# A change to a kernel

A Trainium2 kernel in raw Bass. Each change is traced through the code before it is run; then its result is given, and at the end why.

## The inputs

From the reference program:

~~~python
D_MODEL = 1024
BATCH = 1
SEQ = 1024
DEPTH = 1
DEC_BATCH = 8
DEC_SEQ = 4
PAST_LEN = 4096
PAGE_SIZE = 128
EPS = 1e-6
M_HEADS = 4
M_HD = 128
M_DIM = M_HEADS * M_HD
M_CONV = 4
M_CHUNK = 64
N_HEADS = 8
N_KV = 2
N_HPG = N_HEADS // N_KV
N_HD = 64
N_DIM = N_HEADS * N_HD
CMP_BLK = 32
SEL_BLK = 64
TOPK = 16
WINDOW = 512
SEL_QBLK = 64
WIN_QBLK = 128
FORCE_SCORE = 1e4
NB = 32
MAX_DIST = 1024
MEM_LEN = 256
X_HEADS = 4
X_HD = D_MODEL // X_HEADS
D_FF = 2816
F_CONV = 3
IN_SIZES = (M_DIM, M_DIM, M_HEADS, M_HEADS, M_DIM, N_DIM, 2 * N_KV * N_HD, 2 * N_KV * N_HD, 2 * N_KV * N_HD, 3 * N_HEADS, D_MODEL, D_MODEL)
IN_DIM = 3 * M_DIM + 2 * M_HEADS + N_DIM + 6 * N_KV * N_HD + 3 * N_HEADS + 2 * D_MODEL
kernel_name = 'hybrid_mlstm_nsa_decoder_step'
~~~

The reference program's inputs, by name, type and shape:

~~~text
x_prompt: float32 [1, 1024, 1024]
x_sample: float32 [8, 4, 1024]
mem_prompt: float32 [1, 256, 1024]
cache_nsa_kv: float32 [1, 320, 128, 4, 2, 64]
cache_win_kv: float32 [1, 8, 512, 2, 2, 64]
state_mlstm_C: float32 [1, 8, 4, 128, 128]
state_mlstm_n: float32 [1, 8, 4, 128]
state_mlstm_m: float32 [1, 8, 4]
state_mlstm_conv: float32 [1, 8, 3, 512]
state_ffn_conv: float32 [1, 8, 2, 2816]
cache_mem_kv: float32 [1, 8, 256, 2, 4, 256]
page_table: int32 [8, 32]
rel_bias: float32 [32, 8]
norms: float32 [1, 6, 1024]
w_in: float32 [1, 1024, 4896]
m_gate_b: float32 [1, 2, 4]
m_conv_w: float32 [1, 4, 512]
m_conv_b: float32 [1, 512]
m_wq: float32 [1, 4, 128, 128]
m_wk: float32 [1, 4, 128, 128]
m_norm: float32 [1, 4, 128]
cmp_w1: float32 [1, 2, 2048, 64]
cmp_w2: float32 [1, 2, 64, 64]
cmp_pe: float32 [1, 2, 32, 64]
w_up_m: float32 [1, 512, 1024]
w_up_n: float32 [1, 512, 1024]
w_out: float32 [1, 1024, 1024]
x_wq: float32 [1, 1024, 1024]
x_wkv: float32 [1, 1024, 2048]
x_wo: float32 [1, 1024, 1024]
f_wu: float32 [1, 1024, 2816]
f_wg: float32 [1, 1024, 2816]
f_wd: float32 [1, 2816, 1024]
f_conv_w: float32 [1, 3, 2816]
f_conv_b: float32 [1, 2816]
~~~

## The kernel

This version passes the check below. Parts that the changes do not touch are left out, as marked.

~~~python
from contextlib import ExitStack, contextmanager
import concourse.bass as bass
import numpy as np
from concourse import mybir
F32 = mybir.dt.float32
I32 = mybir.dt.int32
F32R = mybir.dt.float32r
ACT = mybir.ActivationFunctionType
ALU = mybir.AluOpType
AX = mybir.AxisListType
ds = bass.ds
P = 128
D = 1024
KD = D // P
TP = 1024
NTILE = TP // P
NSEQ, TS = 8, 4
NS = NSEQ * TS
T = TP + NS
# ... lines 20 to 22 left out
MH, MD = 4, 128
NH, HD = 8, 64
NPAIR = NH // 2
CB = 32
SB = 64
TOPK = 16
WIN = 512
PAST, PAGE = 4096, 128
NPAGE = PAST // PAGE
NBUCKET, MAX_DIST = 32, 1024
MEM = 256
# ... lines 34 to 58 left out
class Chain:
    def __init__(self, eng, sem, base=0):
        self.eng, self.sem, self.base, self.n = eng, sem, base, 0
    def link(self, ins):
        self.n += 1
        ins.then_inc(self.sem, 1)
        self.eng.wait_ge(self.sem, self.base + self.n)
# ... lines 66 to 73 left out
def clear_runs(nc, used):
    numbers = sorted(s.num for s in used)
    first = [n for n in numbers if n - 1 not in numbers]
    last = [n for n in numbers if n + 1 not in numbers]
# ... lines 78 to 96 left out
def front(nc, A, K, consts, gains, pages, x, high, low, wlow, extra, ring, tokm, tokn, zm, zn, zhalf, hm, cw, gb, sm, psum):
    PASSES = ((0, 512), (512, 512), (1024, TOKW - 1024))
# ... lines 99 to 111 left out
    with stage(nc, "front") as (ctx, sem):
# ... lines 113 to 121 left out
        S = {m: sem(m) for m in names}
# ... lines 123 to 126 left out
        def wait_unit_done(eng, u):
            p, k = divmod(u, KD)
            if k < KD - 1:
                eng.wait_ge(S["unit_done"], (KD - 1) * p + k + 1)
            else:
                eng.wait_ge(S["tile_ready"], n * (p + 1))
        @block.sync
        def _(sp):
            def load_unit(u):
# ... lines 136 to 138 left out
                c, width = PASSES[p]
                sp.dma_start(raw[:, u % 4, 0:width], A["w_tok"][:, k, c:c + width]).then_inc(raw_loaded[u % 4], 16)
# ... lines 141 to 167 left out
        def _(pe):
# ... lines 169 to 188 left out
            def token_group(p, q):
                tiles = GROUPS[p][q]
                last_group = q == len(GROUPS[p]) - 1
                width = PASSES[p][1]
                for k in range(KD):
# ... lines 194 to 202 left out
                    for t in tiles:
# ... lines 204 to 208 left out
                        last = split_product(nc, psum[0:m, s % 7, 0:width], (high[:, k, tok], low[:, k, tok]),
                                             (w[:, 0, 0:width], w[:, 1, 0:width]), k == 0, k == KD - 1)
# ... lines 211 to 239 left out
        def _(act):
            def unit_high(u):
# ... lines 242 to 245 left out
                width = PASSES[p][1]
                nc.scalar.activation(half(u)[:, 0, 0:width], raw[:, u % 4, 0:width], ACT.Copy).then_inc(S["w_high"], 1)
            def drain(s):
                p, t = divmod(s, n)
                m, width = size(t), PASSES[p][1]
                act.wait_ge(S["tile_ready"], s + 1)
                x = psum[0:m, s % 7, 0:width]
# ... lines 253 to 263 left out
            def chunk_high(j):
                if j == 0:
                    act.wait_ge(S["spilled"], 16 * KD)
                elif j == 1:
# ... lines 268 to 276 left out
            act.dma_start(pages[:, :], A["page_table"]).then_inc(S["pages_loaded"], 16)
# ... lines 278 to 332 left out
        def _(ve):
            def unit_low(u):
                width = PASSES[u // KD][1]
                ve.wait_ge(S["w_high"], u + 1)
                h = half(u)
                low_part(nc.vector, h[:, 1, 0:width], raw[:, u % 4, 0:width], h[:, 0, 0:width]).then_inc(S["w_low"], 1)
# ... lines 339 to 409 left out
def mlstm(nc, A, O, K, N, zm, hm, cw, wqk, tokm, tokn, sm, pages, psum):
    lf, b, a = sm["lf"], sm["b"], sm["a"]
    n = NTILE + 1
    R = NTILE * MH
    with stage(nc, "mlstm") as (ctx, sem):
        sb = lambda n, s: ctx.enter_context(nc.sbuf_tensor(n, s, F32))
        qT, kt = sb("qT", [P, MH, TP]), sb("kt", [P, NTILE, MH, MD])
        assert nc.sbuf_base == N["kv_at"] + 4 * NPAGE * 2 * PAGE
# ... lines 418 to 423 left out
        rows = sb("rows", [R, 2, 64 + P])
# ... lines 425 to 429 left out
        names = ("loaded", "conv_kept", "staged", "conv_steps", "conv_ready", "silu_done", "steps", "cum_ready",
                 "og_scaled", "ones_set", "q_ready", "k_ready", "q_copied", "k_copied", "kt_ready", "kt_copied",
                 "rows_ready", "run_steps", "m1_ready", "m1_copied", "last_ready", "carried", "mct_ready", "mrows_ready",
                 "ex_ready", "weights_ready", "mb_ready", "dec_ready", "exp_done", "score_ready", "weighted", "kw_ready", "update_ready",
                 "inter_ready", "intra_ready", "C_ready", "num_ready", "ss_ready", "tail", "square_ready", "root_ready",
                 "scaled", "turned", "h_stored", "C_turned", "finished", "stored")
        S = {n: sem(n) for n in names}
# ... lines 437 to 440 left out
        va = lambda i, h: tokm[:, i, C_V + h * (MD + 1):C_V + (h + 1) * (MD + 1)]
        chunks = lambda v: v.rearrange("p (i h) -> p i h", h=MH)
# ... lines 443 to 454 stand in the diff
            sp.dma_start(mnorm[:, :, :], A["m_norm"].partition_broadcast(P)).then_inc(S["loaded"], 16)
            sp.dma_start(O["p_mconv"], zm[:, :, TP - 3:TP]).then_inc(S["conv_kept"], 16)
            sp.dma_start(N["w1"][:, :, :, :], A["cmp_w1"]).then_inc(N["w1_ahead"], 16)
            sp.wait_ge(S["staged"], 4)
# ... lines 459 to 465 stand in the diff
            sp.dma_start(O["p_m"], mc[0:1, NTILE, :]).then_inc(S["stored"], 16)
            sp.wait_ge(S["stored"], 64)
        @block.gpsimd
        def _(pool):
            ones = tokm[:, 0:NTILE, C_V:C_V + MH * (MD + 1)].rearrange("p t (h v) -> p t h v", h=MH)[:, :, :, MD]
            nc.gpsimd.memset(ones, 1.0).then_inc(S["ones_set"], 1)
            pool.wait_ge(S["loaded"], 32)
            def weigh_keys(i):
# ... lines 474 to 478 left out
                nc.gpsimd.tensor_tensor(kw[:, i % 2, :, :], kt[:, i, :, :], w, ALU.mult).then_inc(S["kw_ready"], 1)
# ... lines 480 to 482 left out
            weigh_keys(0)
            for i in range(1, NTILE):
# ... lines 485 to 491 stand in the diff
                for j, (ready, copied) in enumerate((("q_ready", "q_copied"), ("k_ready", "k_copied"))):
                    if h:
# ... lines 494 to 506 left out
            def spread_maxima(i):
# ... lines 508 to 510 left out
                for h in range(MH):
                    r = MH * i + h
                    last = nc.tensor.matmul(psum[:, 0, h * P:(h + 1) * P], K["ident"][0:R, r:r + 1].to_broadcast([R, P]), rows[:, 1, 64:64 + P],
# ... lines 514 to 522 left out
            def update(i):
                pe.wait_ge(S["kw_ready"], i + 1)
# ... lines 525 to 529 left out
            def from_state(i):
                pe.wait_ge(S["C_ready"], i + 1)
                if i:
                    pe.wait_ge(S["num_ready"], i)
                for h in range(MH):
                    last = nc.tensor.matmul(wide(4)[:, h, :], qT[:, h, i * P:(i + 1) * P], C[:, h, :], start=True, stop=True)
                last.then_inc(S["inter_ready"], 1)
# ... lines 537 to 558 left out
            nc.tensor.transpose(psum[:, GATE, 256:256 + R], rows[:, 0, 64:64 + P], K["ident"][0:R, 0:R]).then_inc(S["m1_ready"], 1)
# ... lines 560 to 562 left out
            nc.tensor.matmul(psum[:, GATE, 320:320 + R], K["last"][:, :], m1[:, :], start=True, stop=True)
            nc.tensor.matmul(psum[:, GATE, 320 + R:320 + 2 * R], K["last"][:, :], b[:, 0:NTILE, :].rearrange("p t h -> p (t h)"),
                             start=True, stop=True).then_inc(S["last_ready"], 1)
# ... lines 566 to 573 left out
            for i in range(NTILE):
# ... lines 575 to 578 left out
                from_state(i)
# ... lines 580 to 593 left out
        def _(act):
# ... lines 595 to 605 left out
            def exponents(i):
                act.wait_ge(S["dec_ready"], i + 1)
                for h in range(MH):
                    ins = nc.scalar.activation(dec[:, i % 2, h, :], dec[:, i % 2, h, :], ACT.Exp, bias=a[:, i, h:h + 1])
# ... lines 610 to 644 left out
        def _(ve):
            ch, conv, run, tail = (Chain(ve, S[k]) for k in ("steps", "conv_steps", "run_steps", "tail"))
            def convolve_sample():
# ... lines 648 to 650 left out
                ve.wait_ge(S["loaded"], 32)
# ... lines 652 to 690 left out
            nc.vector.memset(rows[:, :, 0:64], NEG)
# ... lines 692 to 696 left out
            run.link(nc.vector.tensor_copy(rows[:, 0, 64:64 + P], psum[0:R, GATE, P:2 * P]))
            for j in range(7):
                src, dst = rows[:, j % 2, :], rows[:, 1 - j % 2, :]
                d = 1 << j
                run.link(nc.vector.tensor_tensor(dst[:, 64:64 + P], src[:, 64:64 + P], src[:, 64 - d:64 - d + P], ALU.max))
            run.link(nc.vector.tensor_copy(rows[:, 0, 64:64 + P], rows[:, 1, 64:64 + P]))
# ... lines 703 to 714 left out
            nc.vector.tensor_tensor(rows[:, 1, 64:64 + P], rows[:, 0, 64:64 + P], psum[0:R, GATE, 384:384 + P], ALU.max).then_inc(S["mrows_ready"], 1)
# ... lines 716 to 754 left out
            fin.link(nc.vector.memset(sq[:, 0, 0:1], 0.0))
BRANCHES = CMP, SEL, SLIDE = range(3)
# ... lines 757 to 766 stand in the diff
def block_views(t):
    kc = NCMP + P
    return {"kcmp": t[:, 0:NCMP], "vcmp": t[:, NCMP:kc], "kc": t[:, kc:kc + NSEQ * P].rearrange("p (n b) -> p n b", n=NSEQ),
# ... lines 770 to 775 stand in the diff
        def sb(n, shape):
            nonlocal top
# ... lines 778 to 780 left out
        kv_in = [N["kv"], sb("kv1", [P, NPAGE, 2 * PAGE])]
        NPR = TP // 2
# ... lines 783 to 789 left out
        w1, C = N["w1"], N["C"]
        w2, pb = dead("w2", [P, 2, P]), dead("pb", [P, 8])
        pairs = dead("pairs", [P, 2, 2, NPR + CB // 2])
        act_out, act_own = dead("act", [P, 2, 2, P]), dead("act_own", [P, 2, NCMP])
# ... lines 794 to 808 left out
        names = ("w_loaded", "pe_loaded", "vec_loaded", "small_loaded", "turned_pairs", "own1_ready",
                 "bias_ready", "own_act", "own2_ready", "vec_ready", "vec_copied", "layer1_ready", "act_ready", "layer2_ready", "copied",
                 "qk_ready", "qk_copied", "diag_a_ready", "arow_ready", "steps", "diag_m_ready", "mrow_ready", "last_ready",
                 "exponents_ready", "exps_ready", "differences_ready", "scores_ready", "q_read", "weighted_ready", "intra_ready",
                 "inter_ready", "inter_copied", "inter_turned", "scale_ready", "scale_spread", "masked_ready", "update_ready",
                 "updated", "norm_ready", "num_read", "square_ready", "root_ready", "gated_ready", "turned", "stored", "strip_loaded")
        S = {n: sem(n) for n in names}
        loaded = [sem(f"loaded{b}") for b in range(2)]
        loaded_soft = [N["soft"][f"c{b}"] for b in range(2)]
        block = ctx.enter_context(nc.Block())
        last = NTILE
# ... lines 820 to 826 left out
        SP_N, POOL_N, ACT_N = 12, 11, 9
        def load(eng, n, first, count, done):
            for some in (range(first, first + count),):
                page = [eng.value_load(pages[0:1, n * NPAGE + e:n * NPAGE + e + 1], min_val=0, max_val=N["n_pool"] - 1) for e in some]
                if n >= 2:
                    eng.wait_ge(S["layer1_ready"], 2 * (n - 1))
                for e, g in zip(some, page):
                    eng.dma_start(kv_in[n % 2][:, e, :], A["pool"][ds(g, 1), :, 0:2 * PAGE].rearrange("a p x -> (a p) x")
                                  ).then_inc(done[n % 2], 16)
        def loads_before(n):
            return sum(1 for m in range(1, n + 1) if m % 2 == n % 2)
        def turn_pairs(copy, kv):
            for g in range(2):
                for odd in range(2):
                    copy(pairs[odd * HD:(odd + 1) * HD, kv, g, 0:NPR],
                         zn[g * HD:(g + 1) * HD, Q_KCMP - 4 + kv, odd:TP:2]).then_inc(S["turned_pairs"], 1)
        @block.sync
        def _(sp):
            sp.dma_start(w2[:, :, :], A["cmp_w2"]).then_inc(S["w_loaded"], 16)
            sp.dma_start(rel[:, :], A["rel"]).then_inc(S["vec_loaded"], 16)
            load(sp, 1, 0, SP_N // 2, loaded)
# ... lines 848 to 860 stand in the diff
            sp.dma_start(O["s_C"], C[:, :, :, :]).then_inc(S["stored"], 16)
            sp.wait_ge(S["norm_ready"], 1)
# ... lines 863 to 866 left out
        def _(pool):
            for n in range(1, NSEQ):
                load(pool, n, SP_N + ACT_N, POOL_N, loaded_soft)
        @block.tensor
        def _(pe):
# ... lines 872 to 879 left out
            def spread_row(x, ready, done):
                pe.wait_ge(S[ready], 1)
                nc.tensor.matmul(psum[0:NS, 6, 0:MH * NS], ones[0:NS, 0:NS], tmp[:, :, :].rearrange("p h t -> p (h t)"),
                                 start=True, stop=True).then_inc(S[done], 1)
            def bias_part(q):
# ... lines 885 to 887 left out
                    pe.wait_ge(S["vec_copied"], q)
                nc.tensor.matmul(psum[0:NH, 2, 0:BP], rel[:, :], onehot[:, q * BP:(q + 1) * BP], start=True, stop=True
# ... lines 890 to 899 stand in the diff
                pe.wait_ge(S["vec_copied"], 4)
                pe.wait_ge(S["w_loaded"], 16)
                nc.tensor.matmul(psum[:, 2, 0:NCMP], w2[:, 0, :], act_own[:, 0, :], start=True, stop=True)
                for r in range(0, P, NCMP):
                    mm = nc.tensor.matmul(psum[r:r + NCMP, 2, P:2 * P], act_own[:, 1, :], w2[:, 1, :], start=True, stop=True)
# ... lines 905 to 921 stand in the diff
                    pe.wait_ge(S["copied"], n + 1)
                else:
                    pe.wait_ge(S["copied"], 1)
                nc.tensor.matmul(psum[:, 2, 0:NB], w2[:, 0, :], act_out[:, n % 2, 0, :], start=True, stop=True)
                nc.tensor.matmul(psum[:, 2, P:2 * P], act_out[:, n % 2, 1, :], w2[:, 1, :], start=True, stop=True
                                 ).then_inc(S["layer2_ready"], 1)
            def scores():
                pe.wait_ge(S["qk_copied"], 2)
# ... lines 930 to 935 left out
            def from_state(heads):
                pe.wait_ge(N["C_ahead"], 16)
                for h in heads:
                    for q in range(NSEQ):
                        c = slice(h * NS + q * TS, h * NS + (q + 1) * TS)
                        mm = nc.tensor.matmul(psum[:, 7, c], C[:, q, h, :], qT[:, h, q * TS:(q + 1) * TS], start=True, stop=True)
                mm.then_inc(S["inter_ready"], 1)
            def turn_inter():
                pe.wait_ge(S["inter_copied"], 1)
                pe.wait_ge(S["q_read"], 1)
                for h in range(MH):
                    mm = nc.tensor.transpose(psum[0:NS, 5, h * MD:(h + 1) * MD], inter[:, h, :], ident[:, :])
                mm.then_inc(S["inter_turned"], 1)
            def from_step():
                pe.wait_ge(S["weighted_ready"], 1)
# ... lines 951 to 970 left out
            def turn_out():
                pe.wait_ge(S["gated_ready"], 1)
                for h in range(MH):
# ... lines 974 to 1002 stand in the diff
                second(n - 1)
                if n < 7:
# ... lines 1005 to 1007 left out
                first(n, 1)
# ... lines 1009 to 1012 left out
        def _(act):
            def bias_part(q):
                act.wait_ge(S["vec_ready"], q + 1)
                nc.scalar.activation(onehot[0:NH, q * BP:(q + 1) * BP], psum[0:NH, 2, 0:BP], ACT.Copy).then_inc(S["vec_copied"], 1)
            def gelu(n, kv):
# ... lines 1018 to 1024 stand in the diff
            act.dma_start(mnorm[:, :, :], A["m_norm"].partition_broadcast(NS)).then_inc(S["small_loaded"], 16)
            act.dma_start(n0[:, :, :], A["s_n0t"]).then_inc(S["small_loaded"], 16)
# ... lines 1027 to 1029 left out
            act.wait_ge(S["qk_ready"], 1)
            k = MD ** -0.5
            nc.scalar.activation(qT[:, :, :], heads(psum[:, 3, 0:P]), ACT.Copy).then_inc(S["qk_copied"], 1)
# ... lines 1033 to 1038 stand in the diff
            for h in range(MH):
                nc.scalar.activation(dec[:, h, :], dec[:, h, :], ACT.Exp, bias=sm["a"][0:NS, last, h:h + 1]).then_inc(S["exps_ready"], 1)
            act.wait_ge(S["differences_ready"], 1)
            for v in (sc, emt, wl, sl):
# ... lines 1043 to 1053 stand in the diff
                    nc.scalar.activation(inter[:, :, :], heads(psum[:, 7, 0:P]), ACT.Copy).then_inc(S["inter_copied"], 1)
                gelu(n, 1)
                if n == 2:
                    act.wait_ge(S["square_ready"], 1)
                    nc.scalar.activation(r1[:, :], r1[:, :], ACT.Sqrt).then_inc(S["root_ready"], 1)
                if n + 2 < NSEQ:
                    load(act, n + 2, SP_N, ACT_N, loaded)
        @block.vector
        def _(ve):
# ... lines 1063 to 1066 left out
            def blocks(n):
                ve.wait_ge(S["layer2_ready"], n + 1)
                nc.vector.tensor_copy(N["kc"][:, n, :], psum[:, 2, 0:NB])
                nc.vector.tensor_copy(N["vc"][:, n, :], psum[:, 2, P:2 * P]).then_inc(S["copied"], 1)
# ... lines 1071 to 1092 left out
                                    ).then_inc(S["diag_m_ready"], 1)
            nc.vector.tensor_tensor(sc[:, :], m0[:, :], M[:, :], ALU.subtract)
            nc.vector.tensor_scalar(emt[:, :], Mb[:, MH:2 * MH], -1.0, None, ALU.mult)
# ... lines 1096 to 1101 stand in the diff
            ve.wait_ge(S["last_ready"], 1)
# ... lines 1103 to 1110 stand in the diff
            ch.link(nc.vector.tensor_tensor(nq[:, :], nq[:, :], sc[:, :], ALU.mult))
            nc.vector.tensor_tensor(dec[:, :, :], dec[:, :, :], heads(psum[0:NS, 3, 2 * P:3 * P]), ALU.mult)
            signal(nc.vector.tensor_tensor(kw[:, :, :], kw[:, :, :], per_head(wl[:, :], MD), ALU.mult), "weighted_ready")
# ... lines 1114 to 1118 left out
            nc.vector.tensor_copy(N["kcmp"], psum[:, 2, 0:NCMP])
            nc.vector.tensor_copy(N["vcmp"], psum[:, 2, P:2 * P]).then_inc(S["copied"], 1)
# ... lines 1121 to 1159 left out
    last = list(x.ap[-1])
# ... lines 1161 to 1164 left out
BW = TAILC + NS
# ... lines 1166 to 1172 left out
    after = dict(zip(gaps, own))
# ... lines 1174 to 1182 left out
def sparse_attention(nc, A, O, K, N, zn, hm, tokn, gates, pages, on, ring, tile_at, hm_at, cmp_at, psum):
    items = sparse_items()
    at = {x: u for u, x in enumerate(items)}
    U = len(items)
    NBUF = 3
    FIRST, REST = slice(0, 2), slice(2, None)
    CH = 4 * PAGE
# ... lines 1190 to 1195 left out
    def keys(u):
        br, p, t = items[u]
        first = 0 if br == SEL else max(0, t - WIN // P)
        return first, (t + 1 - first) * P
    def widths(u):
# ... lines 1201 to 1203 left out
        n = NTILE * NCMP if br == CMP else keys(u)[1]
# ... lines 1205 to 1229 left out
    with stage(nc, "nsa") as (ctx, sem):
# ... lines 1231 to 1234 left out
        pb = sb("p", [P, NBUF, 2, TP])
        pt = sb("pt", [P, 2, NTILE, 2, P])
        pc, pct = sb("pc", [P, 2, NTILE, NCMP]), sb("pct", [P, 4, P])
# ... lines 1238 to 1241 left out
        kv = (tile_at("na_kv0", [P, 4, 2 * CH], hm_at), kv1)
# ... lines 1243 to 1246 left out
        bias = tile_at("na_bias", [P, BW], cmp_at)
# ... lines 1248 to 1261 left out
        S = {n: sem(n) for n in names}
        kv_loaded = [sem(f"kv_loaded{j}") for j in range(2)]
        strip_loaded = [sem(f"strip_loaded{j}") for j in range(2)]
        kv_soft = [N["soft"][f"n{j}"] for j in range(2)]
# ... lines 1266 to 1272 left out
        def slot_free(eng, m):
            if m >= 2:
                eng.wait_ge(S["pv_ready"], order[chunk_items[m - 2]] + 1)
            elif m == 0:
                eng.wait_ge(S["hm_kept"], 16)
            else:
                eng.wait_ge(S["scores_ready"], logits_done(at[OWN_BIAS, 0, 0]))
        def load(eng, m, mine, done):
            _, s, c = chunk(m)
            page = [eng.value_load(pages[0:1, i:i + 1], min_val=0, max_val=N["n_pool"] - 1)
                    for i in ((4 * s + b) * NPAGE + 4 * c + p for b, p in mine)]
            slot_free(eng, m)
            for (b, p), g in zip(mine, page):
                eng.dma_start(kv[m % 2][:, b, 2 * PAGE * p:2 * PAGE * (p + 1)],
                              A["pool"][ds(g, 1), :, 2 * PAGE:4 * PAGE].rearrange("a p x -> (a p) x")).then_inc(done[m % 2], 16)
        @block.sync
        def _(sp):
            def load_chunk(m):
                _, s, c = chunk(m)
                if c != WINDOW:
                    return load(sp, m, SP_PAGES, kv_loaded)
                slot_free(sp, m)
                for b in range(4):
                    sp.dma_start(kv[m % 2][:, b, :].rearrange("p (k x) -> p k x", k=2), A["winp"][4 * s + b]
# ... lines 1297 to 1310 left out
            for u in range(U):
# ... lines 1312 to 1314 left out
                if br == CMP and p:
                    sp.wait_ge(S["logits_ready"], logits_done(at[SLIDE, p - 1, NTILE - 1]))
# ... lines 1317 to 1320 left out
                if br == PAGES:
# ... lines 1322 to 1324 left out
                    elif m % 2 == 0:
# ... lines 1326 to 1332 left out
        def _(pool):
            def other_strips(p):
                if p:
                    pool.wait_ge(strip_loaded[p % 2], 32 * ((p + 1) // 2))
                nc.gpsimd.tensor_copy(cstrip[:, p % 2, :, 0:NCMP], backwards(strip(p)[:, :, 0:STRIPW:CB])).then_inc(S["cstrip_ready"], 1)
# ... lines 1338 to 1340 left out
            nc.gpsimd.memset(cstrip[:, :, :, NCMP:CSTRIPW], NEG).then_inc(S["cstrip_ready"], 1)
# ... lines 1342 to 1348 left out
            for u in range(U):
# ... lines 1350 to 1352 left out
                if br == PAGES and chunk_of[u] + 2 < len(chunk_items):
                    load(pool, chunk_of[u] + 2, POOL_PAGES, kv_soft)
        @block.tensor
        def _(pe):
            def page_keys(m, b):
                x = kv[m % 2][:, b, :]
                return x[:, 0:CH] if chunk(m)[2] == WINDOW else x.rearrange("p (a x) -> p a x", x=2 * PAGE)[:, :, 0:PAGE]
            def page_value(m, b, j):
                c = CH + j * P if chunk(m)[2] == WINDOW else 2 * PAGE * j + PAGE
                return kv[m % 2][:, b, c:c + P]
            def scores(u):
# ... lines 1364 to 1374 left out
                for n in pieces_of[u]:
# ... lines 1376 to 1391 left out
                    if br == OWN_BLOCKS:
                        for s in range(2):
                            for b in range(4):
                                r = slice(b * 32, (b + 1) * 32)
                                nc.tensor.matmul(psum[r, bank, s * P:(s + 1) * P], qf[:, s, r], N["kc"][:, 4 * s + b, :], start=True, stop=True)
# ... lines 1397 to 1408 left out
                    for j in range(NTILE if br == CMP else 1):
                        for g in range(2):
                            hs = slice(g * HD, (g + 1) * HD)
                            out = psum[:, bank + g, 0:w]
                            if br == CMP:
                                t = NTILE - 1 - j
                                last = nc.tensor.matmul(out[:, j * NCMP:(j + 1) * NCMP], zn[hs, p, t * P:(t + 1) * P],
                                                        N["kcmp"][hs, :], start=True, stop=True)
# ... lines 1417 to 1422 left out
            def turn(u, some):
# ... lines 1424 to 1426 left out
                if some == FIRST:
                    if br == OWN_BLOCKS:
                        pe.wait_ge(S["own_pc"], 1)
                    elif br == PAGES:
# ... lines 1431 to 1433 left out
                for n in turns_of[u][some]:
# ... lines 1435 to 1444 left out
                    if br == PAGES:
                        x = pb[:, order[u] % NBUF, 0, :]
# ... lines 1447 to 1460 left out
            def between_tiles(u):
                br, s, c = items[u]
                done = tiles_before(u)
                bank = 6 + done % 2
                if done >= 2:
                    pe.wait_ge(S["on_stored"], done - 1)
# ... lines 1467 to 1492 left out
            def values(u):
# ... lines 1494 to 1499 left out
                if br == SEL:
                    done = p * NTILE + t
                    if done >= 2:
                        pe.wait_ge(S["on_stored"], done - 1)
# ... lines 1504 to 1506 left out
                    pe.wait_ge(S["copied"], turns_of[at[CMP, p, 0]][-1] + 1)
# ... lines 1508 to 1529 left out
        def _(act):
# ... lines 1531 to 1561 left out
            def copies(u, some):
                br, p, t = items[u]
                if some == FIRST:
                    if br in (SEL, SLIDE, PAGES) and order[u] >= 2:
                        act.wait_ge(S["pv_ready"], order[u] - 1)
                    if br == CMP and p:
                        act.wait_ge(S["pv_ready"], order[at[SEL, p - 1, NTILE - 1]] + 1)
# ... lines 1569 to 1587 left out
        def _(ve):
# ... lines 1589 to 1592 left out
            def block_logits(u):
                p, n = items[u][1], pieces_of[u][0]
                bias = cstrip[:, p % 2, :, :]
                bias = bass.AP(tensor=bias.tensor, offset=bias.offset, ap=[list(bias.ap[0]), [CSTRIPW, 2], [4, NTILE], [1, NCMP]])
                if p:
                    ve.wait_ge(S["turn_ready"], turns_of[at[CMP, p - 1, 0]][-1] + 1)
                ve.wait_ge(S["cstrip_ready"], p + 2)
                ve.wait_ge(S["scores_ready"], n + 1)
                nc.vector.tensor_tensor(pc[:, :, :, :], psum[:, 2 * (n % 2):2 * (n % 2) + 2, 0:pieces[n][2]].rearrange(
                    "p g (s c) -> p g s c", c=NCMP), bias, ALU.add).then_inc(S["logits_ready"], 1)
# ... lines 1603 to 1607 left out
            def own_bias(u):
# ... lines 1609 to 1612 left out
                nc.vector.tensor_copy(bias[:, 0:CMPC].rearrange("p (e t) -> p e t", e=2), psum[:, bank:bank + 2, :]).then_inc(S["logits_ready"], 1)
# ... lines 1614 to 1633 left out
            def page_logits(u):
# ... lines 1635 to 1639 left out
                done = first_nm[:, 0:1] if tail else snm[:, s, k:k + 1]
# ... lines 1641 to 1821 left out
        S = {n: sem(n) for n in names}
# ... lines 1823 to 1947 left out
def out_and_query(nc, A, K, gains, high, low, y, x, x_low, qx, half, mem, mem_halves, key_high, key_low, ring, psum):
# ... lines 1949 to 1952 left out
    at = {v: i for i, v in enumerate(order)}
# ... lines 1954 to 1956 left out
    pairs = (3, 0, 1, 2)
    with stage(nc, "oq") as (ctx, sem):
# ... lines 1959 to 1967 left out
        S = {m: sem(m) for m in names}
# ... lines 1969 to 1971 left out
        bank = lambda i: psum[:, i % 6, 0:GW]
        def wait_w_low(eng, u):
            if u < 4:
                eng.wait_ge(S["w_low"], u + 1)
            else:
                eng.wait_ge(S["w_low_pool"], u - 3)
        def wait_drained(eng, i):
            u, g = order[i]
            if u < KD:
                n = sum(1 for v, _ in order[:i + 1] if v < KD)
                eng.wait_ge(S["y_copied"], n)
                eng.wait_ge(S["sq_ready"], n)
            else:
                eng.wait_ge(S["queries_stored"], sum(1 for v, _ in order[:i + 1] if v >= KD))
# ... lines 1986 to 2069 left out
        def _(act):
# ... lines 2071 to 2076 left out
            def drain(u, g):
                n = sum(1 for v, _ in order[:at[(u, g)]] if v < KD)
                act.wait_ge(S["steps_done"], a_step(u, g))
                nc.scalar.activation(y[:, u, col(g)], bank(at[(u, g)]), ACT.Copy, scale=gains[:, 1, u:u + 1]).then_inc(S["y_copied"], 1)
                if u == 0:
                    nc.scalar.activation(acc[:, g, :], bank(at[(u, g)]), ACT.Square).then_inc(S["sq_ready"], 1)
                else:
# ... lines 2084 to 2086 left out
                    nc.scalar.activation(sq[:, m % 2, :], bank(at[(u, g)]), ACT.Square).then_inc(S["sq_ready"], 1)
# ... lines 2088 to 2164 left out
        def _(ve):
# ... lines 2166 to 2215 left out
            def drain(u, g):
                ve.wait_ge(S["steps_done"], at[(u, g)] + 1)
                ve.wait_ge(S["row_copied"], g + 1)
                nc.vector.tensor_tensor(qx[:, u - KD, col(g)], bank(at[(u, g)]), row[:, g, :], ALU.mult).then_inc(S["queries_stored"], 1)
# ... lines 2220 to 2278 left out
def memory_keys_values(nc, A, mem, mk, mv, ring_low, key_high, wk, wk_low, wv, wv_low, wv_high, kv, psum):
# ... lines 2280 to 2282 left out
    with stage(nc, "memory") as (ctx, sem):
        names = ("key_ready", "key_kept", "value_ready", "value_kept", "own_loaded", "key_high", "key_low", "wv_high", "wv_low")
        S = {n: sem(n) for n in names}
# ... lines 2286 to 2290 left out
        def _(sp):
# ... lines 2292 to 2295 left out
            for n in range(2, 4):
                sp.dma_start(kv[:, n, :], A["mem_k"][n]).then_inc(S["own_loaded"], 16)
# ... lines 2298 to 2354 left out
def cross(nc, A, O, K, qx, mk, mv, kv, qz, vo, ox, ring, psum):
# ... lines 2356 to 2358 left out
    NRING, NPB = 4, 3
    KEYS_AT, VALUES_AT, OUT_AT = (4, 12), (20, 28), (23, U - 1)
    with stage(nc, "x") as (ctx, sem):
# ... lines 2362 to 2364 left out
        sp_, spt = sb("sp", [P, MEM]), sb("spt", [P, 2, P])
# ... lines 2366 to 2369 left out
        S = {n: sem(n) for n in names}
        loaded = [sem(f"loaded{j}") for j in range(NRING)]
        block = ctx.enter_context(nc.Block())
        @block.sync
        def _(sp):
            for n in range(2):
                sp.dma_start(kv[:, n, :], A["mem_k"][n]).then_inc(S["first_loaded"], 16)
# ... lines 2377 to 2380 left out
            for n in range(NRING, 2 * NSEQ):
                at = (n - NRING) // 4
                if at < 2:
                    sp.wait_ge(S["k_used"], at + 1)
                else:
                    sp.wait_ge(S["s_value_ready"], 2 * (at - 1))
                src = A["mem_k"][n] if n < NSEQ else A["mem_v"][n - NSEQ]
                sp.dma_start(kv[:, n % NRING, :], src).then_inc(loaded[n % NRING], 16)
# ... lines 2389 to 2394 left out
        def _(pe):
# ... lines 2396 to 2420 left out
            def sample_scores(a):
# ... lines 2422 to 2424 left out
                else:
                    for j in range(4):
                        pe.wait_ge(loaded[j], 16)
# ... lines 2428 to 2437 left out
            def sample_values(a):
                pe.wait_ge(S["s_copied"], 1)
                for j in range(4):
                    pe.wait_ge(loaded[j], 16 * (a + 2))
# ... lines 2442 to 2472 left out
        def _(act):
# ... lines 2474 to 2488 left out
            for n in range(-3, U):
# ... lines 2490 to 2493 left out
                if n == KEYS_AT[1] + 1:
                    act.wait_ge(S["s_max"], 1)
                    nc.scalar.activation(sp_[:, :], psum[:, 7, 0:MEM], ACT.Exp, bias=snm[:, 0:1], accum_out=ssum[:, 0:1]).then_inc(S["s_exp"], 1)
# ... lines 2497 to 2560 left out
def feed_forward(nc, A, O, K, gains, ox, high, low, x, y, mid, mid_low, small, extra, spare, ring, tile_at, psum):
# ... lines 2562 to 2570 left out
    at = {v: i for i, v in enumerate(order)}
# ... lines 2572 to 2584 left out
    pairs = (3, 0, 1, 2)
    UP, GATE = (lambda i: FF + 2 * i), (lambda i: FF + 2 * i + 1)
    with stage(nc, "ff") as (ctx, sem):
# ... lines 2588 to 2616 left out
        S = {m: sem(m) for m in names}
# ... lines 2618 to 2620 left out
        bank = lambda v: psum[:, at[v] % 6, 0:GW]
        def wait_w_low(eng, u):
            if u < 4:
                eng.wait_ge(S["w_low_dve"], u + 1)
            else:
                eng.wait_ge(S["w_low"], u - 3)
        def wait_step(eng, u, g):
            eng.wait_ge(S["steps_done"], at[(u, g)] + 1)
        def wait_drained(eng, v):
            if kind(v[0]) == "a":
                eng.wait_ge(S["y_copied"], count[v])
                eng.wait_ge(S["sq_ready"], count[v])
            else:
                eng.wait_ge(S[{"up": "u_stored", "gate": "mid_stored", "down": "y_added"}[kind(v[0])]], count[v])
# ... lines 2635 to 2638 left out
        def _(sp):
# ... lines 2640 to 2649 left out
            sp.dma_start(taps[:, :, :], A["f_conv"]).then_inc(S["loaded"], 16)
            sp.dma_start(state[:, :, :, :], A["f_state"]).then_inc(S["loaded"], 16)
# ... lines 2652 to 2669 left out
        def _(pe):
# ... lines 2671 to 2695 left out
            def column_sums(at_bank, src, n, done):
# ... lines 2697 to 2699 left out
                last.then_inc(S[done], 1)
            def to_row(at_bank, src, done):
# ... lines 2702 to 2704 left out
                last.then_inc(S[done], 1)
# ... lines 2706 to 2755 left out
        def _(act):
# ... lines 2757 to 2800 left out
            def gelu(i, g):
                act.wait_ge(S["conv_ready"], count[(UP(i), g)])
                c = cv_of(i)[:, col(g)]
                nc.scalar.activation(c, c, ACT.Gelu_apprx_tanh).then_inc(S["gelu_ready"], 1)
# ... lines 2805 to 2926 left out
        def _(ve):
# ... lines 2928 to 2941 left out
            def mean_of(at_bank, n, g, ready, done):
                ve.wait_ge(S[ready], g + 1)
                c = slice(NT * g, NT * (g + 1))
                nc.vector.tensor_scalar(rstd[0:TW, n, c], psum[0:TW, at_bank, c], 1.0 / D, EPS, ALU.mult, ALU.add).then_inc(S[done], 1)
            def factor_of(n, g, ready, done):
                ve.wait_ge(S[ready], g + 1)
                r = rstd[0:TW, n, NT * g:NT * (g + 1)]
                nc.vector.reciprocal(r, r).then_inc(S[done], 1)
# ... lines 2950 to 3107 left out
            ve.wait_ge(S["loaded"], 32)
# ... lines 3109 to 3178 left out
def build(nc, A, O):
    with ExitStack() as ctx:
# ... lines 3181 to 3187 left out
        psum = ctx.enter_context(nc.psum_tensor("psum", [P, 8, 512], F32))
# ... lines 3189 to 3193 left out
        pages = ctx.enter_context(nc.sbuf_tensor("pages", [1, NSEQ * NPAGE], I32))
# ... lines 3195 to 3211 left out
        with ExitStack() as c:
            N = {"n_pool": A["pool"].shape[0],
                 "soft": {n: ctx.enter_context(nc.semaphore(n)) for n in ("c0", "c1", "n0", "n1")}}
            N.update({n: ctx.enter_context(nc.semaphore(n)) for n in ("w1_ahead", "C_ahead", "kv_ahead", "kv_ahead_soft")})
            tile_at = lambda name, shape, at: nc.alloc_sbuf_tensor_at(name, shape, F32, offset=at)
            N.update(kv_at=nc.sbuf_base, kv=tile_at("first_pages", [P, NPAGE, 2 * PAGE], nc.sbuf_base),
                     w1=tile_at("block_w1", [P, 2, CB // 2, HD], W1_AT), C=tile_at("sample_C", [P, NSEQ, MH, MD], place["low"] + 4 * 4 * T))
# ... lines 3219 to 3247 left out
        with ExitStack() as c:
            mk, mv = sb("mk", [P, KD, MEM], c), sb("mv", [P, 2, D], c)
            kv = tile_at("x_kv", [P, 4, KD * MEM], high_at)
# ... lines 3251 to 3292 left out
def lay_out(v):
# ... lines 3294 to 3299 left out
    at, parts = 0, []
# ... lines 3301 to 3317 left out
    w1 = v["cmp_w1"][0].reshape(2, CB, HD, HD)
# ... lines 3319 to 3377 left out
def kernel(**inputs):
# ... lines 3379 to 3383 left out
    A = {n: nc.dram_tensor("in_" + n, a.shape, mybir.dt.from_np(a.dtype), kind="ExternalInput").ap() for n, a in L.items()}
    for n, s in SCRATCH.items():
        A[n] = nc.dram_tensor(n, s, F32, kind="Internal").ap()
# ... lines 3387 to 3389 left out
    R = {n: r["out_" + n] for n in OUTS}
    y = R["y"].transpose(2, 1, 0).reshape(T, D)
    kz, kt = R["zkv"].transpose(2, 1, 0), R["tkv"].transpose(1, 0, 2).reshape(-1, 2, P)[:T]
    rows = np.stack([kz[:, 0], kz[:, 1], kz[:, 2], kt[:, 0]], axis=1).reshape(T, 4, 2, HD)
# ... lines 3394 to 3408 left out
~~~

## The check

Each version is built for the chip and then run in the instruction-level simulator with its race detector on. The run must end, and the outputs must be finite and agree with the reference within bounds. A version can fail by a data race, a semaphore race, a deadlock, NaN or inf, wrong values, a read of memory that it has not written, or a refusal by the build. The simulator fills memory that was never written with NaN and refuses most reads of bytes that still belong to an earlier tile.

## Change 1, to the kernel above

~~~diff
--- before.py
+++ after.py
@@ -443,12 +443,22 @@
         SC, EMT, WL, SL = range(4)
         GATE, LASTS, ROWS = 7, 7, 7
         num = kT
-        def first_sequence(eng, some, done):
-            page = [eng.value_load(pages[0:1, e:e + 1], min_val=0, max_val=N["n_pool"] - 1) for e in some]
+        def page_numbers(eng, some):
+            return [eng.value_load(pages[0:1, e:e + 1], min_val=0, max_val=N["n_pool"] - 1) for e in some]
+        def first_page(eng, e, g, done):
+            eng.dma_start(N["kv"][:, e, :], A["pool"][ds(g, 1), :, 0:2 * PAGE].rearrange("a p x -> (a p) x")).then_inc(done, 16)
+        def pages_over_keys(eng, done):
+            later = range(NPAGE // 2, NPAGE)
+            page = page_numbers(eng, later)
+            for i in range(NTILE):
+                eng.wait_ge(S["kw_ready"], i + 1)
+                for e in (2 * i, 2 * i + 1):
+                    first_page(eng, later[e], page[e], done)
+        def pages_over_queries(eng, some, done):
+            page = page_numbers(eng, some)
             eng.wait_ge(S["inter_ready"], NTILE)
-            eng.wait_ge(S["kw_ready"], NTILE)
             for e, g in zip(some, page):
-                eng.dma_start(N["kv"][:, e, :], A["pool"][ds(g, 1), :, 0:2 * PAGE].rearrange("a p x -> (a p) x")).then_inc(done, 16)
+                first_page(eng, e, g, done)
         @block.sync
         def _(sp):
             sp.dma_start(xs[:, :, :, 0:3], A["m_state"]).then_inc(S["loaded"], 16)
@@ -459,7 +469,8 @@
             sp.dma_start(O["s_mconv"], xs[:, :, :, TS:TS + 3]).then_inc(S["stored"], 16)
             sp.wait_ge(S["conv_kept"], 16)
             sp.dma_start(N["C"][:, :, :, :], A["s_C0"]).then_inc(N["C_ahead"], 16)
-            first_sequence(sp, range(0, NPAGE, 2), N["kv_ahead"])
+            pages_over_keys(sp, N["kv_ahead"])
+            pages_over_queries(sp, range(0, NPAGE // 2, 2), N["kv_ahead"])
             sp.wait_ge(S["finished"], 3)
             sp.dma_start(O["p_C"], Ct[:, :, :]).then_inc(S["stored"], 16)
             sp.dma_start(O["p_n"], cn[:, :]).then_inc(S["stored"], 16)
@@ -485,7 +496,7 @@
                 weigh_keys(i)
                 scale_output_gate(i - 1)
             scale_output_gate(NTILE - 1)
-            first_sequence(pool, range(1, NPAGE, 2), N["kv_ahead_soft"])
+            pages_over_queries(pool, range(1, NPAGE // 2, 2), N["kv_ahead_soft"])
         @block.tensor
         def _(pe):
             def project_head(h):
@@ -757,10 +768,10 @@
 BIASW = TP + P
 NCMP = TP // CB
 STRIPW, CSTRIPW, WSTRIPW = TP, NCMP + 4 * (NTILE - 1), WIN + P
-def first_layer(nc, w1, psum, bank, width, kv, rows):
+def first_layer(nc, w1, psum, bank, at, width, kv, rows):
     for j in range(CB // 2):
         for g in range(2):
-            last = nc.tensor.matmul(psum[g * HD:(g + 1) * HD, bank, 0:width], w1[:, kv, j, :], rows(g, j),
+            last = nc.tensor.matmul(psum[g * HD:(g + 1) * HD, bank, at:at + width], w1[:, kv, j, :], rows(g, j),
                                     start=(j == 0), stop=(j == CB // 2 - 1))
     return last
 BLOCKS_W = NCMP + P + 2 * NSEQ * P
@@ -770,6 +781,7 @@
             "vc": t[:, kc + NSEQ * P:BLOCKS_W].rearrange("p (n b) -> p n b", n=NSEQ)}
 def states_and_blocks(nc, A, O, K, N, zn, hm, tokm, sm, pages, ring, tile_at, spare, psum):
     NB = PAST // CB
+    OWN_AT = 2 * NB
     with stage(nc, "sab") as (ctx, sem):
         assert nc.sbuf_base == N["kv_at"]
         top = N["kv_at"] + 4 * NPAGE * 2 * PAGE
@@ -848,13 +860,14 @@
             sp.wait_ge(S["qk_ready"], 1)
             sp.dma_start(onehot, A["onehot"]).then_inc(S["vec_loaded"], 16)
             load(sp, 1, SP_N // 2, SP_N - SP_N // 2, loaded)
+            load(sp, 2, 0, SP_N, loaded)
+            load(sp, 3, 0, SP_N, loaded)
             sp.wait_ge(S["vec_copied"], 4)
             sp.dma_start(A["bias_vec"], onehot[0:NH, :]).then_inc(S["stored"], 16)
-            load(sp, 2, 0, SP_N, loaded)
             sp.wait_ge(S["stored"], 16)
             for g in range(2):
                 sp.dma_start(ring[:, g, :], bias_source(A, NPAIR * g)).then_inc(S["strip_loaded"], 16)
-            for n in range(3, NSEQ):
+            for n in range(4, NSEQ):
                 load(sp, n, 0, SP_N, loaded)
             sp.wait_ge(S["strip_loaded"], 32)
             sp.wait_ge(S["updated"], NSEQ)
@@ -890,10 +903,9 @@
                                  ).then_inc(S["vec_ready"], 1)
             def own_first(kv):
                 if kv == 0:
-                    pe.wait_ge(N["w1_ahead"], 16)
                     pe.wait_ge(S["pe_loaded"], 32)
                     pe.wait_ge(S["turned_pairs"], 8)
-                first_layer(nc, w1, psum, kv, NCMP + 1, kv, lambda g, j: pairs[:, kv, g, j:j + CB // 2 * NCMP + 1:CB // 2]
+                first_layer(nc, w1, psum, kv, OWN_AT, NCMP + 1, kv, lambda g, j: pairs[:, kv, g, j:j + CB // 2 * NCMP + 1:CB // 2]
                             ).then_inc(S["own1_ready"], 1)
             def own_second():
                 pe.wait_ge(S["own_act"], 2)
@@ -905,17 +917,16 @@
                 mm.then_inc(S["own2_ready"], 1)
             def first(n, kv):
                 if kv == 0 and n == 0:
-                    pe.wait_ge(N["kv_ahead"], 16 * NPAGE // 2)
-                    pe.wait_ge(N["kv_ahead_soft"], 16 * NPAGE // 2)
+                    pe.wait_ge(N["w1_ahead"], 16)
+                    pe.wait_ge(N["kv_ahead"], 16 * (NPAGE // 2 + NPAGE // 4))
+                    pe.wait_ge(N["kv_ahead_soft"], 16 * NPAGE // 4)
                 elif kv == 0:
                     pe.wait_ge(loaded[n % 2], 16 * (SP_N + ACT_N) * loads_before(n))
                     pe.wait_ge(loaded_soft[n % 2], 16 * POOL_N * loads_before(n))
-                if n == 0:
-                    pe.wait_ge(S["own_act"], kv + 1)
-                else:
-                    pe.wait_ge(S["act_ready"], 2 * (n - 1) + kv + 1)
+                if n >= 2:
+                    pe.wait_ge(S["act_ready"], 2 * (n - 2) + kv + 1)
                 c = lambda g, j: slice((2 * kv + g) * PAGE // 2 + j * PAGE // CB, (2 * kv + g) * PAGE // 2 + (j + 1) * PAGE // CB)
-                first_layer(nc, w1, psum, kv, NB, kv, lambda g, j: kv_in[n % 2][:, :, c(g, j)]).then_inc(S["layer1_ready"], 1)
+                first_layer(nc, w1, psum, n % 2, kv * NB, NB, kv, lambda g, j: kv_in[n % 2][:, :, c(g, j)]).then_inc(S["layer1_ready"], 1)
             def second(n):
                 pe.wait_ge(S["act_ready"], 2 * n + 2)
                 if n:
@@ -974,29 +985,29 @@
                     mm = nc.tensor.transpose(psum[:, 5, h * NS:(h + 1) * NS], num[:, h, :], ident[0:NS, 0:NS])
                 mm.then_inc(S["turned"], 1)
             queries_keys()
+            first(0, 0)
+            first(0, 1)
             spread_row(a, "diag_a_ready", "arow_ready")
             own_first(0)
             scores()
+            own_first(1)
             spread_row(M, "diag_m_ready", "mrow_ready")
             last_entries()
+            first(1, 0)
             bias_part(0)
+            first(1, 1)
             bias_part(1)
-            own_first(1)
+            from_state((0, 1))
             bias_part(2)
+            from_state((2, 3))
             bias_part(3)
-            first(0, 0)
+            first(2, 0)
             own_second()
-            first(0, 1)
-            from_state((0, 1))
-            first(1, 0)
             second(0)
-            from_state((2, 3))
-            first(1, 1)
+            first(2, 1)
             turn_inter()
-            first(2, 0)
             second(1)
             from_step()
-            first(2, 1)
             spread_scales()
             for n in range(3, NSEQ):
                 first(n, 0)
@@ -1018,7 +1029,7 @@
                 act.wait_ge(S["layer1_ready"], 2 * n + kv + 1)
                 if n >= 2:
                     act.wait_ge(S["layer2_ready"], n - 1)
-                nc.scalar.activation(act_out[:, n % 2, kv, :], psum[:, kv, 0:NB], ACT.Gelu_apprx_tanh, bias=pb[:, kv:kv + 1]
+                nc.scalar.activation(act_out[:, n % 2, kv, :], psum[:, n % 2, kv * NB:(kv + 1) * NB], ACT.Gelu_apprx_tanh, bias=pb[:, kv:kv + 1]
                                      ).then_inc(S["act_ready"], 1)
             for g in range(2):
                 act.dma_start(pairs[:, :, g, NPR:], A["cmp_pe"]).then_inc(S["pe_loaded"], 16)
@@ -1033,6 +1044,13 @@
             nc.scalar.activation(kT[:, :, :], heads(psum[:, 3, P:2 * P]), ACT.Copy, scale=k).then_inc(S["qk_copied"], 1)
             nc.scalar.activation(kw[:, :, :], heads(psum[0:NS, 4, :]), ACT.Copy, scale=k).then_inc(S["qk_copied"], 1)
             load(act, 1, SP_N, ACT_N, loaded)
+            act.wait_ge(S["bias_ready"], 1)
+            for kv in range(2):
+                nc.scalar.activation(act_own[:, kv, :], psum[:, kv, OWN_AT:OWN_AT + NCMP], ACT.Gelu_apprx_tanh, bias=pb[:, kv:kv + 1]
+                                     ).then_inc(S["own_act"], 1)
+            gelu(0, 0)
+            gelu(0, 1)
+            load(act, 2, SP_N, ACT_N, loaded)
             bias_part(0)
             bias_part(1)
             act.wait_ge(S["exponents_ready"], 1)
@@ -1043,11 +1061,7 @@
                 nc.scalar.activation(v[:, :], v[:, :], ACT.Exp).then_inc(S["exps_ready"], 1)
             bias_part(2)
             bias_part(3)
-            act.wait_ge(S["bias_ready"], 1)
-            for kv in range(2):
-                nc.scalar.activation(act_own[:, kv, :], psum[:, kv, 0:NCMP], ACT.Gelu_apprx_tanh, bias=pb[:, kv:kv + 1]
-                                     ).then_inc(S["own_act"], 1)
-            for n in range(NSEQ):
+            for n in range(1, NSEQ):
                 gelu(n, 0)
                 if n == 1:
                     act.wait_ge(S["inter_ready"], 2)
@@ -1096,6 +1110,8 @@
             ve.wait_ge(S["qk_ready"], 1)
             signal(nc.vector.tensor_tensor(sq[:, :, :], heads(psum[0:NS, 5, :]), n0[:, :, :], ALU.mult), "q_read")
             ch.link(nc.vector.tensor_reduce(nq[:, :], sq[:, :, :], AX.X, ALU.add))
+            ve.wait_ge(S["own1_ready"], 2)
+            nc.vector.tensor_copy(pb[:, 0:2], psum[:, 0:2, OWN_AT + NCMP]).then_inc(S["bias_ready"], 1)
             ve.wait_ge(S["mrow_ready"], 1)
             nc.vector.tensor_tensor(dec[:, :, :], per_all(K["scausal_t"][0:NS, 0:NS]), heads(psum[0:NS, 6, 0:P]), ALU.subtract
                                     ).then_inc(S["exponents_ready"], 1)
@@ -1103,8 +1119,6 @@
             ch.link(nc.vector.tensor_copy(ML[:, :], psum[0:NS, 3, 3 * P:3 * P + 2 * MH]))
             nc.vector.tensor_tensor(wl[:, :], a, ML[:, 0:MH], ALU.subtract)
             signal(nc.vector.tensor_tensor(sl[:, :], m0[:, :], ML[:, 0:MH], ALU.subtract), "differences_ready")
-            ve.wait_ge(S["own1_ready"], 2)
-            nc.vector.tensor_copy(pb[:, 0:2], psum[:, 0:2, NCMP]).then_inc(S["bias_ready"], 1)
             ve.wait_ge(S["scores_ready"], 1)
             ve.wait_ge(S["exps_ready"], 8)
             ve.wait_ge(S["qk_copied"], 3)
~~~

### Trace

1. The hunks, in order.
 - mlstm helpers: `first_sequence` becomes `pages_over_keys` (pages 16..31, gated per chunk on `kw_ready`) and `pages_over_queries` (pages 0..15, gated on `inter_ready`). They touch `N["kv"]`, `kv_ahead` and `kv_ahead_soft`.
 - mlstm SP and Pool: SP issues 16 + 8 pages, Pool issues 8.
 - `first_layer`: gains a column offset `at`. `OWN_AT = 2 * NB` is added.
 - SP in sab: loads 2 and 3 move ahead of the `vec_copied` wait.
 - `own_first` and `first`: PSUM columns and banks change, waits on `own_act` vanish, and `act_ready` is awaited only for n >= 2.
 - PE order: `first(0, *)` moves to the front, and `first(1, *)` goes around `bias_part(0)`.
 - ACT: `gelu` reads bank `n % 2`. The own activations, `gelu(0, *)` and `load(act, 2)` move forward.
 - DVE: the `pb` copy moves ahead of the `mrow_ready` wait and reads column `OWN_AT + NCMP`.

2. Page overlay in mlstm. `qT` is 4·1024·4 = 16 KiB per partition and `kt` is 8·4·128·4 = 16 KiB. A page is 256·4 = 1 KiB, and the assert puts the end of `kt` at `kv_at` + 32 KiB. So pages 0..15 cover `qT`, and page 16+2i starts at `kt` chunk i.
 - i = 0 waits `kw_ready` 1 and loads 16 and 17. i = 3 waits 4 and loads 22 and 23. i = 7 waits 8 and loads 30 and 31. `weigh_keys(i)` reads `kt[:, i]` and signals on that very instruction.
 - Other accesses to `kt` lie in omitted lines. So do the other `qT` readers; the printed one, `from_state`, is closed by `inter_ready` 8.

3. Counts for the pages. SP posts 16 + len(range(0,16,2)) = 24 increments of 16, and Pool posts 8. The new waits are `16 * (32//2 + 32//4)` = 384 and `16 * 32 // 4` = 128. They match exactly, and all 32 pages are named once.

4. Does any wait form a cycle in sab?
 - SP `load(2)` needs `layer1_ready` 2, from `first(0, 1)`, which needs only mlstm's pages and `w1_ahead`.
 - SP `load(3)` needs `layer1_ready` 4, from `first(1, 1)`. That stands behind `bias_part(0)`, whose `onehot` DMA SP issued earlier, and behind load 1, already issued by SP, ACT and Pool.
 - ACT waits `bias_ready`, from DVE after `own1_ready` 2. PE reaches `own_first(1)` after `scores`, whose printed wait is `qk_copied` 2, signalled before that ACT wait.
 - ACT `bias_part(0)` follows `gelu(0, *)`, which needs `layer1_ready` 2. No cycle shows.

5. PSUM columns. NB = 4096//32 = 128, so `first(n, 0)` takes columns 0..127, `first(n, 1)` takes 128..255, and `own_first` takes 256..288 (NCMP + 1 = 33). They are disjoint and inside 512. Each group finishes before the next group's start in the same bank, so clearing the bits costs no data; `g` = 0 and 1 lie in different quadrants. The values stay intact. What remains is who touches a bank at the same moment.

6. Question: is `first(1, 0)` ordered after the readers of bank 1's own columns? It now writes `psum[.., 1, 0:128]`.
 - The readers of bank 1 are DVE `tensor_copy(pb[:, 0:2], psum[:, 0:2, OWN_AT + NCMP])` and ACT `activation(act_own[:, 1, :], psum[:, 1, 256:288])`.
 - For n = 1 the waits are `loaded[1]` and `loaded_soft[1]`, which are DMA counts. `if n >= 2` skips `act_ready`, and `own_act` is gone.
 - PE reaches it through `spread_row(M, "diag_m_ready", ...)`, signalled by DVE before the `pb` copy, and `last_entries()`.

7. Could the omitted body of `last_entries` supply the order? The diff does not alter it. In the passing version ACT raised `own_act` only after `bias_part(3)`, and PE ran `last_entries` before `bias_part(0)`. A wait there on `own_act` or `act_ready` would have hung. The ACT signals raised between `own_act` and `bias_part(0)` are just those two, so ACT's read of bank 1 is unordered with the matmuls of `first(1, 0)`. When load 1 has arrived early, PE may write bank 1 while ACT or DVE reads it.

8. Now the steady state, where the two halves share a bank. Take n = 3.
 - PE runs `first(3, 0)` into bank 1, columns 0..127, raising `layer1_ready` to 7. Then `second(2)` waits `act_ready` 6, then `first(3, 1)` writes bank 1, columns 128..255; its wait is `act_ready` 2·1+1+1 = 4, already met.
 - ACT, after `gelu(2, 1)` raises `act_ready` to 6, may issue `load(act, 4)` and then `gelu(3, 0)`, which waits `layer1_ready` 7 and reads `psum[:, 1, 0:128]`.
 - `gelu(3, 0)` raises `act_ready` to 7, and nothing before `first(3, 1)` waits for 7. So the read and 32 matmuls into the same bank, on the same quadrants, are unordered.

9. Middle and last trips. For n = 5 the same pair meets in bank 1: `first(5, 1)` waits 8 while `gelu(5, 0)` raises 11. For n = 7 it is `first(7, 1)` against `gelu(7, 0)`, again in bank 1. n = 2 is like it in bank 0: `second(0)` and `turn_inter` stand before `first(2, 1)`, and neither waits for `gelu(2, 0)`, which needs `layer1_ready` 5.
 - In the old code `kv` picked the bank, so `gelu(n, 0)` read bank 0 while `first(n, 1)` wrote bank 1. That separation is gone.

10. Do disjoint columns excuse it? The Trainium skill, PSUM page, says that a TensorE write and a ScalarE read on one bank and quadrant at once raise `PSUM_COLLISION`, even at disjoint columns, and that hardware does not arbitrate. So distinct columns do not close the question.

11. Remaining places.
 - `first(2, 0)` waits only `act_ready` 1, but `bias_part(3)` on PE waits `vec_copied` 3, which ACT raises after `gelu(0, 1)`; bank 0 is closed there.
 - `first(3, 0)` follows `second(1)`, which waits `act_ready` 4; closed.
 - `gelu(1, 0)` stands behind ACT `bias_part(3)`, so behind PE `first(1, 1)`; closed.
 - `own_second` waits `own_act` 2, and `pb` is written before `bias_ready`.

12. Weighing. Counts, columns and overlay agree, and no cycle was found. Two bank conflicts stand: `first(1, 0)` and `first(1, 1)` against the own-column readers, dependent on DMA timing and met first, and `first(n, 1)` against `gelu(n, 0)` for n from 2, which the schedule makes likely to overlap on every trip. Both are accesses to one PSUM bank that nothing orders. The forecast is a data race by PSUM bank conflict; the residual doubt is whether the detector flags disjoint columns of one bank.

Verdict before the run: it fails with a data race (chance of passing: 10 in 100).

### Result

The version failed with a data race.

~~~text
PsumBankConflict: PSUM bank conflict (core 0): DVE READ(psum) and the earlier PE WRITE(psum) both use PSUM bank 1, partitions 0-31, and nothing orders them: the earlier instruction is PE instruction #2002 and engine DVE is only synchronized with PE instructions through #1993.
Prior Instruction I-6149 :  PE Matmult out=[dt.float32@psum_set+512:[[4096, 64], [1, 128]]] in=[dt.float32@sab_kv1_3660_set+12:[[8192, 128], [256, 32], [1, 4]], dt.float32@block_w1_2257_set+192:[[2048, 128], [1, 64]]] start_tensor_calc=False stop_tensor_calc=False tile_size=(128, 64) tile_position=(0, 0) 
Current Instruction I-7766 : DVE TensorCopy wait:S[sab_own1_ready]>=2 out=[dt.float32@sab_pb_3662_set:[[8, 128], [1, 2]]] in=[dt.float32@psum_set+288:[[4096, 128], [512, 2]]]  update:S[sab_bias_ready]++1
~~~

## Trying a fix

Step 6 found this: PE #2002 writes bank 1 (`psum_set+512`) from `sab_kv1`, so it is `first(1, 0)`; DVE's read at `psum_set+288` is the `pb` copy. Awaiting `own_act` 2 covers both readers. Step 8's pair needs `gelu` to await both halves.

~~~diff
--- before.py
+++ after.py
@@ -924,5 +924,7 @@
                     pe.wait_ge(loaded[n % 2], 16 * (SP_N + ACT_N) * loads_before(n))
                     pe.wait_ge(loaded_soft[n % 2], 16 * POOL_N * loads_before(n))
-                if n >= 2:
+                if n == 1:
+                    pe.wait_ge(S["own_act"], 2)
+                elif n >= 2:
                     pe.wait_ge(S["act_ready"], 2 * (n - 2) + kv + 1)
                 c = lambda g, j: slice((2 * kv + g) * PAGE // 2 + j * PAGE // CB, (2 * kv + g) * PAGE // 2 + (j + 1) * PAGE // CB)
@@ -1027,5 +1029,5 @@
                 nc.scalar.activation(onehot[0:NH, q * BP:(q + 1) * BP], psum[0:NH, 2, 0:BP], ACT.Copy).then_inc(S["vec_copied"], 1)
             def gelu(n, kv):
-                act.wait_ge(S["layer1_ready"], 2 * n + kv + 1)
+                act.wait_ge(S["layer1_ready"], 2 * n + 2)
                 if n >= 2:
                     act.wait_ge(S["layer2_ready"], n - 1)
~~~

`own_act` 2 follows `bias_ready`, so `first(1, 0)` comes after the DVE and ACT reads; `own_first(1)` already precedes it on PE. `gelu(n, 0)` now follows `first(n, 1)`, which needs at most `act_ready` 2n, so no cycle shows. `second(n - 2)`, or `bias_part(3)` for n = 2, protects the next write. Left-out waits and the memory under the earlier-written `act_out` remain risks. Chance of passing: 83 in 100.

The patched version passed the check.

The run confirms the two order edits together; neither was tested alone, and nothing was run on a chip. The patch cures the fault. The order, columns and banks of the change stay. It gives up two overlaps: `first(1, 0)` and `first(1, 1)` no longer run beside the own activations, nor `gelu(n, 0)` beside `first(n, 1)`. No other printed place needs mending. The forecast left the unprinted waits and the memory under `act_out` open; the pass raised nothing there.

## Why change 1 failed

The deciding rule is the Trainium skill's PSUM page: a TensorE write and a VectorE or ScalarE read on one bank and quadrant at the same time collide even at disjoint columns. Before the change `first(0, kv)` awaited `own_act`, and later trips `act_ready`, both behind `bias_ready`; `kv` also kept the halves in separate banks. An overlap on the chip would raise `PSUM_COLLISION` and likely corrupt the bias (not run).

The trace in hindsight. Steps 6 and 10 decided it, and the DVE reader named in step 6 is the reported one.

Step 9 is false: "`second(0)` and `turn_inter` stand before `first(2, 1)`". The new order is `first(2, 0)`, `own_second()`, `second(0)`, `first(2, 1)`, `turn_inter()`. Its finding survives, since `first(2, 1)` waited only for `act_ready` 2.

Step 7 argued over the unseen body of `last_entries` for ACT signals only; for DVE the message supplies the missing proof.

The second conflict, `first(n, 1)` against `gelu(n, 0)`, was never reported, because no run had the first one cured and the second left in. The printed lines show it for `n` = 2. For `n` from 3, step 8's "nothing before `first(3, 1)` waits for 7" rests on the left-out lines between `second(n - 1)` and `first(n, 1)`, and for `n` = 3 the step also passes over ACT's wait on `square_ready`. In the patched version `gelu` waits for both halves. Step 12's doubt about disjoint columns is settled: a read of column 288 was refused against a write to columns 0 to 127.

To carry over. When matmul outputs are repacked into other columns or banks of PSUM, or waits are dropped, check every matmul write against each access that another engine may make at the same time to the same bank and quadrant, including small side reads such as a bias column.
